# A change to a kernel

A Trainium2 kernel in raw Bass for eight cores. Each change is traced through the code before it is run; then its result is given, and at the end why.

## The inputs

From the reference program:

~~~python
D_MODEL = 1024
BATCH = 8
SEQ = 2048
DEPTH = 2
DEC_BATCH = 128
DEC_SEQ = 1
PAST_LEN = 16384
N_EVEN = (DEPTH + 1) // 2
N_ODD = DEPTH // 2
EPS = 1e-6
MEM_LEN = 256
X_HEADS = 4
X_HEAD_DIM = D_MODEL // X_HEADS
D_A = D_MODEL // 2
CONV_A_W = 31
D_B = D_MODEL // 2
POOL_WINDOWS = (2, 4, 8, 16)
MAX_POOL = 16
POOL_GROUP_DIM = D_B // len(POOL_WINDOWS)
D_C = D_MODEL // 2
C_HEADS = 4
C_HEAD_DIM = D_C // C_HEADS
CHUNK = 128
D_D = D_MODEL // 2
CONV_D_W = 3
D_FF = ((8 * D_MODEL + 3 * 256 - 1) // (3 * 256)) * 256
def setup_inputs(seed: int = 0) -> dict:
    key = jax.random.key(seed)
    ks = iter(jax.random.split(key, 40))
    f_in_even = 2 * D_A + D_B
    f_in_odd = 2 * D_C + 3 * D_D
    return {
        'x_prompt': _nrm(next(ks), (BATCH, SEQ, D_MODEL), 1.0),
        'x_sample': _nrm(next(ks), (DEC_BATCH, DEC_SEQ, D_MODEL), 1.0),
        'mem_prompt': _nrm(next(ks), (BATCH, MEM_LEN, D_MODEL), 1.0),
        'state_convA': _nrm(next(ks), (N_EVEN, DEC_BATCH, CONV_A_W - 1, D_A), 0.5),
        'state_poolB': _nrm(next(ks), (N_EVEN, DEC_BATCH, MAX_POOL - 1, D_B), 1.0),
        'state_convD': _nrm(next(ks), (N_ODD, DEC_BATCH, CONV_D_W - 1, D_D), 0.5),
        'cache_mem_k': _nrm(next(ks), (DEPTH, DEC_BATCH, MEM_LEN, X_HEADS, X_HEAD_DIM), 1.0),
        'cache_mem_v': _nrm(next(ks), (DEPTH, DEC_BATCH, MEM_LEN, X_HEADS, X_HEAD_DIM), 1.0),
        'norm_mix': 1.0 + _nrm(next(ks), (DEPTH, D_MODEL), 0.01),
        'norm_x': 1.0 + _nrm(next(ks), (DEPTH, D_MODEL), 0.01),
        'norm_ffn': 1.0 + _nrm(next(ks), (DEPTH, D_MODEL), 0.01),
        'norm_final': 1.0 + _nrm(next(ks), (D_MODEL,), 0.01),
        'w_in_even': _nrm(next(ks), (N_EVEN, D_MODEL, f_in_even), D_MODEL ** -0.5),
        'conv_a_w': _nrm(next(ks), (N_EVEN, CONV_A_W, D_A), CONV_A_W ** -0.5),
        'conv_a_b': _nrm(next(ks), (N_EVEN, D_A), 0.01),
        'ln_a_g': 1.0 + _nrm(next(ks), (N_EVEN, D_A), 0.01),
        'ln_a_b': _nrm(next(ks), (N_EVEN, D_A), 0.01),
        'pool_b_w': _nrm(next(ks), (N_EVEN, len(POOL_WINDOWS), POOL_GROUP_DIM, POOL_GROUP_DIM), POOL_GROUP_DIM ** -0.5),
        'pool_b_scale': 1.0 + _nrm(next(ks), (N_EVEN, D_B), 0.1),
        'w_out_even': _nrm(next(ks), (N_EVEN, D_A + D_B, D_MODEL), (D_A + D_B) ** -0.5),
        'w_in_odd': _nrm(next(ks), (N_ODD, D_MODEL, f_in_odd), D_MODEL ** -0.5),
        'ln_c_g': 1.0 + _nrm(next(ks), (N_ODD, D_C), 0.01),
        'ln_c_b': _nrm(next(ks), (N_ODD, D_C), 0.01),
        'ws_c': _nrm(next(ks), (N_ODD, C_HEADS, CHUNK, CHUNK), CHUNK ** -0.5),
        'bs_c': 1.0 + _nrm(next(ks), (N_ODD, C_HEADS, CHUNK), 0.01),
        'conv_d_w': _nrm(next(ks), (N_ODD, CONV_D_W, D_D), CONV_D_W ** -0.5),
        'w_out_odd': _nrm(next(ks), (N_ODD, D_C + D_D, D_MODEL), (D_C + D_D) ** -0.5),
        'wq_x': _nrm(next(ks), (DEPTH, D_MODEL, D_MODEL), D_MODEL ** -0.5),
        'wk_x': _nrm(next(ks), (DEPTH, D_MODEL, D_MODEL), D_MODEL ** -0.5),
        'wv_x': _nrm(next(ks), (DEPTH, D_MODEL, D_MODEL), D_MODEL ** -0.5),
        'wo_x': _nrm(next(ks), (DEPTH, D_MODEL, D_MODEL), D_MODEL ** -0.5),
        'w_gate': _nrm(next(ks), (DEPTH, D_MODEL, D_FF), D_MODEL ** -0.5),
        'w_up': _nrm(next(ks), (DEPTH, D_MODEL, D_FF), D_MODEL ** -0.5),
        'w_down': _nrm(next(ks), (DEPTH, D_FF, D_MODEL), D_FF ** -0.5),
    }
~~~

## The kernel

This version passes the check below. Parts that the changes do not touch are left out, as marked.

~~~python
import numpy as np
import concourse.bass as bass
import concourse.mybir as mybir
from concourse.bass_utils import run_bass_kernel_spmd
from contextlib import ExitStack
F32 = mybir.dt.float32
BF16 = mybir.dt.bfloat16
I32 = mybir.dt.int32
ALU = mybir.AluOpType
AF = mybir.ActivationFunctionType
AX = mybir.AxisListType
NCORE = 8
D = 1024
SEQ = 2048
NS = 16
DFF = 2816
EPS = 1e-6
S = "s"
PT4 = (0, 1, 2, 3)
G_MIX, G_X, G_FFN = 0, 16, 32
C_AB, C_LAG, C_LAB, C_PBS, C_LCG, C_LCB, C_DW, C_W30 = 56, 60, 64, 68, 72, 76, 80, 92
NPRM = 96
FFN = [((0, 2), (2, 2)), ((4, 3), (7, 3)), ((10, 3), (13, 3)), ((16, 3), (19, 3))]
UNITS = [(g, f, n) for g, us in enumerate(FFN) for f, n in us]
def g_first(g):
    return FFN[g][0][0]
def g_len(g):
    return sum(n for _, n in FFN[g])
# ... lines 29 to 35 stand in the diff
    "p_const", "p_raw", "p_wsf",
    "m_prm", "m_mem", "m_hist", "m_kv", "m_x", "m_rms", "m_even", "m_conv", "m_ln", "m_pool", "m_out", "m_tok", "m_kt",
    "m_q", "m_s", "m_pt", "m_o", "m_skt", "m_ss", "m_sp", "m_so", "m_sot", "m_g", "m_u", "m_d", "m_oddu", "m_v", "m_gate", "m_odd", "m_y", "m_kv1", "m_kt1",
    "a_mem", "a_stg", "a_x", "a_sq", "a_ln", "a_rstd", "a_sig", "a_zb", "a_cab", "a_csq", "a_lnt", "a_lny", "a_pooly", "a_tok", "a_kt",
    "a_q", "a_p", "a_pt", "a_o", "a_skt", "a_sexp", "a_sot", "a_silu", "a_u", "a_vr", "a_vs", "a_gc", "a_ysq", "a_yr", "a_kv1",
    "v_const", "v_prm", "v_hist", "v_h", "v_ht", "v_add", "v_zh", "v_za", "v_sconv", "v_lnt", "v_lny", "v_pool", "v_pooled", "v_zbh",
# ... lines 42 to 44 left out
class Table:
# ... lines 46 to 48 left out
        self.before = {}
        self.after = {}
# ... lines 51 to 57 left out
    def tick(self, kind, key, by=1, frees=None):
        self.n[kind] += by
        self.value[kind, key] = self.n[kind]
# ... lines 61 to 63 left out
    def land(self, kind, key):
        return self.tick(kind, key, 16)
    def bank(self, key, hold=False):
# ... lines 67 to 73 left out
        self.before[key] = self.last[b]
# ... lines 75 to 80 left out
class Engine:
# ... lines 82 to 85 left out
    def wait_ge(self, kind, key):
        self.wait_value(kind, self.t.value[kind, key] if self.e.real else self.t.value.get((kind, key), 1))
# ... lines 88 to 91 left out
    def bank(self, key, hold=False):
# ... lines 93 to 98 left out
    def then_inc(self, sem, by):
        return self
    def wait_ge(self, sem, v):
        return self
# ... lines 103 to 121 left out
def build_program():
# ... lines 123 to 127 left out
    x_p = din("x_p", [SEQ, D]); x_s = din("x_s", [NS, D]); mem = din("mem", [256, D])
# ... lines 129 to 144 left out
    with ExitStack() as es:
        T = Table()
# ... lines 147 to 150 left out
        hA = sbt("hA", [128, 8192], F32)
# ... lines 152 to 177 left out
        yS = sbt("yS", [128, 8, NS], BF16)
        rstdS = sbt("rstdS", [128, NS], F32)
        tS = sbt("tS", [128, 8, NS], F32)
        aS = [sbt("aS%d" % i, [128, 4, NS], F32) for i in range(4)]
# ... lines 182 to 187 left out
        slots = sbt("slots", [128, 12288], F32)
        WW = 11640
        W = sbt("W", [128, WW], F32)
        pb = [es.enter_context(nc.psum_tensor("pb%d" % i, [128, 512], F32)) for i in range(8)]
        def av(region, off, shape, dt):
            n = 1
            for s in shape[1:]:
                n *= s
            words = n if dt in (F32, I32) else (n + 1) // 2
            w0 = off // 4
            ap = region[0:shape[0], w0:w0 + words]
            if dt != F32:
                ap = ap.bitcast(dt)
            if len(shape) >= 3:
                names = "abcdef"[:len(shape) - 1]
                kw = {names[i]: shape[i + 1] for i in range(1, len(names))}
                ap = ap.rearrange("p (%s) -> p %s" % (" ".join(names), " ".join(names)), **kw)
            return ap
        def bf(b):
            return pb[b][:, :].bitcast(BF16)
        def bk(key):
            return pb[T.bank_of[key]]
        hT = [av(hA, 8192 * i, [128, 8, 512], BF16) for i in PT4]
        S3 = 16384
# ... lines 212 to 214 left out
        Win = av(slots, 0, [128, 8, 1536], BF16)
        Wout_e = av(slots, 24576, [128, 8, D], BF16)
        CW = av(slots, 40960, [128, 128, 32], BF16)
        ca = av(hA, S3, [128, 4, 512], F32)
        yTe = av(hA, S3 + 8192, [128, 8, 512], BF16)
# ... lines 220 to 223 left out
        za = av(W, 36080, [128, 4, 542], BF16)
        pooled = av(W, 40416, [128, 4, 512], BF16)
        csq = av(W, 40416, [128, 4, 512], BF16)
# ... lines 227 to 233 stand in the diff
        kvw = [av(x2w, 0, [128, 8, 512], BF16), av(x2w, 8192, [128, 8, 512], BF16), av(x3w, 4096, [128, 8, 512], BF16)]
        memT = av(x3w, 0, [128, 8, 256], BF16)
        stg = [av(x3w, 12288 + 2048 * i, [128, 512], F32) for i in range(2)]
        memB = av(x3w, 4096, [128, 2, D], BF16)
        xsS = av(W, 10368, [NS, D], F32)
# ... lines 239 to 243 left out
        sta = ktw[0:120, 0:1024].rearrange("p (j f) -> p j f", f=256)
        wrep = vpw[0:120, 0:256]
        stb = vpw[0:120, 256:768].rearrange("p (j f) -> p j f", f=256)
        mem1 = KT[:, :, :].rearrange("p a b -> p (a b)").rearrange("p (c f) -> p c f", f=D)
# ... lines 248 to 254 left out
        Wq = av(slots, 0, [128, 8, D], BF16)
        PT = av(slots, 16384, [128, 8, 512], BF16)
        oT = av(slots, 24576, [128, 8, 512], BF16)
        Wo = av(slots, 32768, [128, 8, D], BF16)
# ... lines 259 to 261 left out
        KV = [av(W, o, [128, 2, D], BF16) for o in (30720, 34816, 22528)]
        KTs = av(W, 22528, [128, 8, 256], BF16)
        q_tm = av(W, 26624, [NS, D], BF16)
# ... lines 265 to 275 left out
        bC = av(slots, 18432, [128, 512], F32)
        bsH = av(slots, 20480, [1, 512], BF16)
        bsL = av(slots, 21504, [1, 512], BF16)
        WD = [av(slots, 24576 + 12288 * i, [128, 8, 3, 256], BF16) for i in range(2)]
        Wout_o = av(hA, S3, [128, 8, D], BF16)
# ... lines 281 to 283 left out
        yTo = av(W, 22528, [128, 8, 512], BF16)
        gd = av(W, 30720, [128, 4, 514], F32)
        toko = [av(W, 38944 + 2048 * i, [128, 512], F32) for i in range(2)]
        gF = av(W, 30720, [128, D], F32)
        ys = [av(W, 35008, [128, D], F32), av(W, 39104, [128, D], F32), av(hA, 0, [128, D], F32), av(hA, 4096, [128, D], F32)]
        def hbuf(n, t):
            return hT[t] if n[:3] == "ffn" else hT[t % 2]
        def gcol(n):
            return {"mix0": G_MIX, "mix1": G_MIX + 8, "x0": G_X, "x1": G_X + 8, "ffn0": G_FFN, "ffn1": G_FFN + 8}[n]
        def x_ready(n, t):
            if n == "mix0":
                return "a_x", t
            o = {"x0": "m0", "ffn0": "a0", "x1": "m1", "ffn1": "a1"}.get(n)
# ... lines 297 to 310 left out
        def sp_prog(p):
            e = p.e
# ... lines 313 to 330 stand in the diff
            e.dma_start(out=o_sd[:, 0:1, :], in_=st_d[:, 1:2, :]).then_inc(*T.land("d_odd", "sd"))
            e.dma_start(out=ws00[:], in_=ws_c[0, :, 0, 0].partition_broadcast(128), allow_slow_non_contiguous=True).then_inc(*T.land("d_w00", 0))
            e.dma_start(out=bs0[:], in_=bs_c[0, :, 0].partition_broadcast(128), allow_slow_non_contiguous=True).then_inc(*T.land("d_w00", 1))
            for i, (key, dst, n) in enumerate((("sa", o_sa[:, 29, :], NS), ("sb", o_sb[:, 14, :], NS), ("pa", o_pa[:, :], 30), ("pb", o_pb[:, :], 15))):
                p.wait_ge("a_tok", key)
                e.dma_start(out=dst, in_=tok[i % 2][0:n, :]).then_inc(*T.land("d_otok%d" % (i % 2), key))
# ... lines 337 to 344 left out
            e.dma_start(out=wsf, in_=ws_c[0].rearrange("h i j -> i h j")).then_inc(*T.land("d_wsf", 0))
            e.dma_start(out=std, in_=st_d[:, :, :]).then_inc(*T.land("d_histd", 0))
            e.dma_start(out=wdrep, in_=conv_d_w[0, 0:2, :].partition_broadcast(NS)).then_inc(*T.land("d_histd", 1))
            e.dma_start(out=bsF, in_=bs_c[0].rearrange("h i -> (h i)").partition_broadcast(1)).then_inc(*T.land("d_bs", 0))
# ... lines 349 to 351 left out
            for i, (key, dst, n) in enumerate((("sc", o_sc[:, :], NS), ("sd", o_sd[:, 1, :], NS))):
                p.wait_ge("a_tok", key)
                e.dma_start(out=dst, in_=toko[i][0:n, :]).then_inc(*T.land("d_otok%d" % i, key))
# ... lines 355 to 357 left out
            e.dma_start(out=o_pd[:, :], in_=toko[0][0:2, :]).then_inc(*T.land("d_otok0", "pd"))
# ... lines 359 to 361 left out
            for t in PT4:
                sp_y(p, t)
# ... lines 364 to 377 stand in the diff
            if t:
                p.wait_ge("m_conv", (t - 1, c0 + 1))
# ... lines 380 to 385 left out
        def sp_hist(p, hf):
            cols = slice(256 * hf, 256 * hf + 256)
            if hf == 0:
                for s in (2, 3):
                    p.wait_ge("m_x", (3, s, 1))
            else:
                p.wait_ge("m_hist", ("b", 0))
            for j in range(4):
                p.e.dma_start(out=sta[:, j, :], in_=st_a[4 * j:4 * j + 4, :, cols].rearrange("n k f -> (n k) f")).then_inc(*T.land("d_hista", (hf, j)))
                p.e.dma_start(out=wrep[30 * j:30 * j + 30, :], in_=conv_a_w[0, 0:30, cols]).then_inc(*T.land("d_hista", (hf, 4 + j)))
            for j in range(2):
                p.e.dma_start(out=stb[:, j, :], in_=st_b[8 * j:8 * j + 8, :, cols].rearrange("n k f -> (n k) f")).then_inc(*T.land("d_histb", (hf, j)))
# ... lines 398 to 409 left out
        def pool_prog(p):
# ... lines 411 to 435 left out
            e.dma_start(out=poolw[:], in_=pool_b_w[0].rearrange("g c e -> c g e")).then_inc(*T.land("d_poolw", 0))
            e.dma_start(out=memB, in_=mem.rearrange("(c p) f -> p c f", p=128)).then_inc(*T.land("d_mem", 0))
# ... lines 438 to 458 left out
            p.wait_ge("d_wsf", 0)
# ... lines 460 to 472 left out
        def pool_w(p, dst, src, lo, hi, kind, key):
            src = src.rearrange("(k p) f -> p k f", p=128)
            for k0 in range(0, 8, 2):
                p.e.dma_start(out=dst[:, k0:k0 + 2, :], in_=src[:, k0:k0 + 2, lo:hi]).then_inc(*T.land(kind, key))
# ... lines 477 to 516 left out
        def pool_attn(p, l):
            if l == 0:
# ... lines 519 to 521 left out
                p.wait_ge("m_out", ("m0", 3, 7))
# ... lines 523 to 578 left out
        def pe_prog(p):
# ... lines 580 to 582 left out
            p.wait_ge("d_r1", C_W30)
            b = p.bank("prm")
            e.transpose(out=pb[b][:, 0:128], in_=R1, identity=ident_f[:]).then_inc(*T.tick("m_prm", "prm"))
            p.wait_ge("d_w4", 7)
# ... lines 587 to 589 left out
            pe_rms(p, "mix0", 0)
            p.wait_ge("d_xsmp", 0)
# ... lines 592 to 594 left out
            i.then_inc(*T.tick("m_x", S))
            pe_rms(p, "mix0", S)
# ... lines 597 to 599 left out
            pe_rms(p, "mix0", 1)
            pe_pool(p, 0)
            pe_conv(p, 0)
# ... lines 603 to 605 left out
            for t in (1, 2):
                pe_x(p, t + 1, (0, 1))
                pe_out(p, "m0", Wout_e, yTe, t - 1, (0, 4))
                pe_x(p, t + 1, (2, 3))
                pe_out(p, "m0", Wout_e, yTe, t - 1, (4, 8))
                pe_rms(p, "mix0", t + 1)
                if t == 1:
                    pe_kv(p, 2)
                pe_pool(p, t)
                pe_conv(p, t)
                pe_in(p, t + 1)
# ... lines 617 to 640 stand in the diff
            pe_v(p, 0)
            pe_u(p, 0)
            pe_chb(p, 0)
            pe_chb_sample(p)
            pe_ln(p, "c", S)
            for t in PT4:
                pe_gate(p, t)
                if t < 3:
                    pe_v(p, t + 1)
                    p.wait_ge("d_wodd", 0)
                    pe_out(p, "m1", Wout_o, yTo, t)
                    if t == 0:
                        pe_out_sample(p, "m1", Wout_o, yS)
                    pe_rms(p, *(("mix1", t + 2) if t < 2 else ("x1", 0)))
                    pe_u(p, t + 1)
                    pe_chb(p, t + 1)
                    if t == 0:
                        pe_rms(p, "x1", S)
                        pe_tok(p, "sc", lambda c: aS[1][:, c, :], NS, ("a_lny", ("c", S, 3)))
# ... lines 660 to 672 stand in the diff
                        kc = kq * 4 + k4
                        inst = e.transpose(out=pb[b][:, k4 * 128:(k4 + 1) * 128], in_=xs[i][:, kc * 128:(kc + 1) * 128], identity=ident_f[:])
                    inst.then_inc(*T.tick("m_x", (t, s, kq)))
        def pe_mem(p):
            p.wait_ge("v_const", "id")
            p.wait_ge("d_mem", 0)
# ... lines 679 to 683 left out
        def pe_rms(p, n, t):
            p.wait_ge("a_sq", (n, t))
            b = p.bank(("rms", n, t))
            if t == S:
                group(p, pb[b][:, 0:NS], [(ones_rms[:], hS[:, k, :]) for k in range(8)]).then_inc(*T.tick("m_rms", (n, t)))
            else:
                group(p, pb[b][:, :], [(ones_rms[:], hbuf(n, t)[:, k, :]) for k in range(8)]).then_inc(*T.tick("m_rms", (n, t)))
        def pe_hist(p, hf):
# ... lines 692 to 699 left out
            p.wait_ge("d_histb", (hf, 1))
# ... lines 701 to 778 left out
        def pe_conv(p, t):
            if t == 0:
                p.wait_ge("v_prm", "CW")
            for c in range(4):
                p.wait_ge("d_z4%d" % (c // 2), (t, 3, 3))
                b = p.bank(("conv", t, c))
                for q in range(8):
                    for j in range(4):
                        i = p.e.matmul(pb[b][32 * j:32 * j + 32, :], lhsT=CW[:, q * 16 + 4 * c + j, :], rhs=Z4[:, c, j, 4 * q:4 * q + 512], start=q == 0, stop=q == 7,
                                       tile_position=(0, 32 * j))
                i.then_inc(*T.tick("m_conv", (t, c)))
        def pe_pool(p, t):
            p.wait_ge("d_poolw", 0)
            for g in range(4):
                p.wait_ge("v_pooled", (t, g))
                b = p.bank(("pool", t, g))
                p.e.matmul(pb[b][:, :], lhsT=poolw[:, g, :], rhs=pooled[:, g, :], start=True, stop=True).then_inc(*T.tick("m_pool", (t, g)))
        def pe_pool_sample(p):
            p.wait_ge("v_pooled", S)
            b = p.bank("pools")
            for g in range(4):
                i = p.e.matmul(pb[b][:, g * NS:(g + 1) * NS], lhsT=poolw[:, g, :], rhs=bS[0][:, g, :], start=True, stop=True)
            i.then_inc(*T.tick("m_pool", S))
        def pe_ln(p, n, t):
            if t == S:
                p.wait_ge("a_csq", (n, S))
                b = p.bank(("lns", n))
                group(p, pb[b][:, 0:NS], [(ones_ln[:], bS[0][:, c, :]) for c in range(4)])
                group(p, pb[b][:, NS:2 * NS], [(ones_ln[:], bS[1][:, c, :]) for c in range(4)]).then_inc(*T.tick("m_ln", (n, S)))
                return
            p.wait_ge("a_csq", (t, 3))
            for k, src in (("lnm", yTe), ("lnq", csq)):
                b = p.bank((k, t))
                group(p, pb[b][:, :], [(ones_ln[:], src[:, c, :]) for c in range(4)]).then_inc(*T.tick("m_ln", (t, k)))
        def pe_out(p, n, w, src, t, part=(0, 8)):
            if part[0] == 0:
                if n == "m0":
                    p.wait_ge("d_wout", 0)
                    p.wait_ge("a_lny", (t, 3))
                    p.wait_ge("a_pooly", (t, 3))
                elif n == "m1":
                    p.wait_ge("v_yg", (t, 3))
                    p.wait_ge("v_dy", (t, 3))
                else:
                    p.wait_ge("a_o", (int(n[1]), t, 7))
            for oc in range(*part):
                b = p.bank(("out", n, t, oc))
                group(p, pb[b][:, :], [(w[:, kc, oc * 128:(oc + 1) * 128], src[:, kc, :]) for kc in range(8)]).then_inc(*T.tick("m_out", (n, t, oc)))
        def pe_out_sample(p, n, w, src):
            if n == "m0":
                p.wait_ge("a_lny", ("a", S, 3))
                p.wait_ge("a_pooly", S)
            elif n == "m1":
                p.wait_ge("v_dy", S)
            else:
                p.wait_ge("a_o", (int(n[1]), S))
            b = p.bank(("out", n, S))
            for oc in range(8):
                i = group(p, pb[b][:, oc * NS:(oc + 1) * NS], [(w[:, kc, oc * 128:(oc + 1) * 128], src[:, kc, :]) for kc in range(8)])
            i.then_inc(*T.tick("m_out", (n, S)))
        def pe_tok(p, key, srcs, nrow, after):
            p.wait_ge(*after)
            b = p.bank(("tok", key))
            for c in range(4):
                i = p.e.transpose(out=pb[b][0:nrow, c * 128:(c + 1) * 128], in_=srcs(c), identity=ident_f[:])
            i.then_inc(*T.tick("m_tok", key))
        def pe_q(p, l, t, lo, hi):
            if lo == 0:
# ... lines 847 to 853 stand in the diff
                tk = slice(s * 128, (s + 1) * 128)
                p.wait_ge("a_q", (l, t, 7))
# ... lines 856 to 874 left out
            def filler(t, part):
                if part < 2:
                    r = (4 * part, 4 * part + 4)
                    if t == 0:
                        mixer_out(r)
                    else:
                        if t == 1 and part == 0:
                            p.wait_ge("d_wo", l)
                        pe_out(p, "a%d" % l, Wo, oT, t - 1, r)
                elif t < 3:
                    pe_q(p, l, t + 1, *((0, 3), (3, 6), (6, 8))[part - 2])
# ... lines 886 to 894 stand in the diff
                scores(t, 0)
                scores(t, 1)
# ... lines 897 to 906 left out
                if t < 2:
                    pe_rms(p, "x%d" % l, t + 2)
                if t == 3:
                    pe_rms(p, "ffn%d" % l, 2)
# ... lines 911 to 919 left out
                elif t == 0:
# ... lines 921 to 924 left out
                if 0 < t < 3:
                    pe_rms(p, "ffn%d" % l, t - 1)
# ... lines 927 to 929 left out
            pe_out(p, "a%d" % l, Wo, oT, 3)
# ... lines 931 to 1014 left out
        def pe_down(p, l, g, t, part=(0, 8)):
# ... lines 1016 to 1101 left out
        def act_prog(p):
# ... lines 1103 to 1105 left out
            def rows(r0, src, n):
                e.dma_start(out=R1[r0:r0 + n, :], in_=src.rearrange("(c p) -> c p", p=128) if n <= 8 else src.rearrange("l (c p) -> (l c) p", p=128)).then_inc(*T.land("d_r1", r0))
# ... lines 1108 to 1111 left out
            for q in range(8):
                n = 4 if q < 7 else 3
                e.dma_start(out=R2[q * 16:(q + 1) * 16, 0:32 * n].rearrange("g (s c) -> g s c", c=32),
                            in_=conv_a_w[0, 4 * q:4 * q + n, :].rearrange("s (g c) -> g s c", c=32)).then_inc(*T.land("d_w4", q))
            act_x(p, 0, range(4))
            act_sq(p, "mix0", 0)
            p.wait_ge("p_const", "rms")
            act_rstd(p, "mix0", 0)
            p.wait_ge("m_x", S)
            e.activation(out=xS[:], in_=bk(("x", S))[:, 0:8 * NS].rearrange("p (a t) -> p a t", t=NS), func=AF.Copy).then_inc(*T.tick("a_x", S, frees=("x", S)))
            act_sq(p, "mix0", S)
            act_rstd(p, "mix0", S)
# ... lines 1124 to 1129 left out
            act_sq(p, "mix0", 1)
            act_rstd(p, "mix0", 1)
            act_pooly(p, 0)
            act_conv(p, 0)
# ... lines 1134 to 1136 left out
            for t in (1, 2):
                act_x(p, t + 1, (0, 1))
                act_x(p, t + 1, (2, 3))
                act_sq(p, "mix0", t + 1)
                act_rstd(p, "mix0", t + 1)
                if t == 1:
                    act_kv(p, 2)
                act_pooly(p, t)
                act_conv(p, t)
                act_in(p, t + 1)
                if t == 1:
                    act_in_sample(p)
# ... lines 1149 to 1155 stand in the diff
                i = e.activation(out=yS[:, 4 + g, :], in_=bk("pools")[:, g * NS:(g + 1) * NS], func=AF.Identity, scale=prm[:, C_PBS + g:C_PBS + g + 1])
            i.then_inc(*T.tick("a_pooly", S, frees="pools"))
# ... lines 1158 to 1169 stand in the diff
            act_u(p, 0)
            act_chb(p, 0)
            p.wait_ge("m_odd", S)
            e.activation(out=aS[3][:], in_=bk("chbs")[:, 0:64].rearrange("p (c t) -> p c t", t=NS), func=AF.Copy).then_inc(*T.tick("a_gc", S))
            act_ln_sample(p, "c", aS[1], lambda c: aS[1][:, c, :], AF.Identity, C_LCG, C_LCB, ("a_vs", "v"))
            for t in PT4:
                if t < 3:
                    act_v(p, t + 1)
                    act_sq(p, *(("mix1", t + 2) if t < 2 else ("x1", 0)))
                    act_rstd(p, *(("mix1", t + 2) if t < 2 else ("x1", 0)))
                    act_u(p, t + 1)
                    act_chb(p, t + 1)
                    if t == 0:
                        act_sq(p, "x1", S)
                        act_rstd(p, "x1", S)
                        act_tok(p, "sc", toko[0], NS)
                        act_tok(p, "sd", toko[1], NS)
# ... lines 1187 to 1193 stand in the diff
                for mc in range(2):
                    p.wait_ge("d_stg%d" % mc, (3, mc))
            for s in blocks:
                for kq in range(2):
                    p.wait_ge("m_x", (t, s, kq))
                    p.e.activation(out=xT[t][:, kq * 4:kq * 4 + 4, s * 128:(s + 1) * 128], in_=bk(("x", t, s, kq))[:, :].rearrange("p (a t) -> p a t", t=128), func=AF.Copy).then_inc(
                        *T.tick("a_x", t, frees=("x", t, s, kq)))
        def act_sq(p, n, t):
            p.wait_ge(*x_ready(n, t))
            if t == S:
                if p.norm_s is not None:
                    p.wait_ge("v_h", (p.norm_s, S))
                p.e.activation(out=hS[:], in_=xS[:], func=AF.Square).then_inc(*T.tick("a_sq", (n, S)))
                return
            after = h_free(n, t)
            if after is not None:
                p.wait_ge(*after)
            if n[:3] == "ffn" and t == 3:
                p.wait_ge("v_act", (int(n[3]), 1, 0))
            p.e.activation(out=hbuf(n, t), in_=xT[t][:], func=AF.Square).then_inc(*T.tick("a_sq", (n, t)))
        def act_rstd(p, n, t):
            r = rstdS[:] if t == S else rstd
            b = bk(("rms", n, t))
            p.wait_ge("m_rms", (n, t))
            if t == S:
                p.norm_s = n
            else:
                if p.norm is not None:
                    p.wait_ge("v_h", p.norm)
                p.norm = (n, t)
            p.e.activation(out=r, in_=b[:, 0:NS] if t == S else b[:, :], func=AF.Ln, bias=eps_t[:, 0:1], scale=1.0).then_inc(*T.tick("a_ln", (n, t), frees=("rms", n, t)))
            p.wait_ge("a_ln", (n, t))
            p.e.activation(out=r, in_=r, func=AF.Exp, scale=-0.5).then_inc(*T.tick("a_rstd", (n, t)))
# ... lines 1227 to 1235 left out
        def act_kt(p):
            p.wait_ge("m_hist", ("b", 1))
            for mc in range(2):
                p.wait_ge("m_kt", 0)
                p.e.activation(out=KT[:, :, mc * 128:(mc + 1) * 128], in_=bf(T.bank_of["kt", mc]).rearrange("p (a t) -> p a t", t=128), func=AF.Copy).then_inc(
                    *T.tick("a_kt", 0, frees=("kt", mc)))
# ... lines 1242 to 1256 left out
        def act_in(p, t):
            e = p.e
            for c in range(4):
                p.wait_ge("m_even", (t, c, "g"))
                if c or t:
                    p.wait_ge("v_za", (t, c - 1) if c else (t - 1, 3))
# ... lines 1263 to 1266 left out
                if c == 1 and t:
                    act_ln(p, t - 1)
            if t:
                act_lny(p, t - 1)
        def act_in_sample(p):
            b = bk("evs")
            p.wait_ge("m_even", S)
            p.e.activation(out=aS[2][:], in_=b[:, 64:128].rearrange("p (c t) -> p c t", t=NS), func=AF.Sigmoid).then_inc(*T.tick("a_sig", S))
            p.e.activation(out=aS[0][:], in_=b[:, 128:192].rearrange("p (c t) -> p c t", t=NS), func=AF.Copy).then_inc(*T.tick("a_zb", S, frees="evs"))
        def act_conv(p, t):
            e = p.e
            for c in range(4):
                b = bk(("conv", t, c))
                p.wait_ge("m_conv", (t, c))
                if t:
                    p.wait_ge("a_lny", (t - 1, 3))
                bias = prm[:, C_AB + c:C_AB + c + 1]
                e.activation(out=ca[:, c, :], in_=b[:, :], func=AF.Identity, bias=bias, scale=1.0).then_inc(*T.tick("a_cab", (t, c, "f"), frees=("conv", t, c)))
                e.activation(out=yTe[:, c, :], in_=b[:, :], func=AF.Identity, bias=bias, scale=1.0).then_inc(*T.tick("a_cab", (t, c), frees=("conv", t, c)))
                e.activation(out=csq[:, c, :], in_=b[:, :], func=AF.Square, bias=bias, scale=1.0).then_inc(*T.tick("a_csq", (t, c), frees=("conv", t, c)))
        def act_pooly(p, t):
            for g in range(4):
                p.wait_ge("m_pool", (t, g))
                p.e.activation(out=yTe[:, 4 + g, :], in_=bk(("pool", t, g))[:, :], func=AF.Identity, scale=prm[:, C_PBS + g:C_PBS + g + 1]).then_inc(
                    *T.tick("a_pooly", (t, g), frees=("pool", t, g)))
        def act_ln(p, t):
            e = p.e
            p.wait_ge("m_ln", (t, "lnq"))
            if t:
                p.wait_ge("v_lny", (t - 1, 3))
            b = bk(("lnm", t))
            e.activation(out=tmp1, in_=b[:, :], func=AF.Square).then_inc(*T.tick("a_lnt", (t, "m2")))
            e.activation(out=tmp2, in_=b[:, :], func=AF.Copy).then_inc(*T.tick("a_lnt", (t, "mu"), frees=("lnm", t)))
            p.wait_ge("v_lnt", t)
            e.activation(out=tmp1, in_=tmp1, func=AF.Ln, bias=eps_t[:, 0:1], scale=1.0).then_inc(*T.tick("a_lnt", (t, "ln")))
            p.wait_ge("a_lnt", (t, "ln"))
            e.activation(out=tmp1, in_=tmp1, func=AF.Exp, scale=-0.5).then_inc(*T.tick("a_lnt", (t, "rs")))
            if t == 3:
                act_lny(p, t)
        def act_lny(p, t):
            for c in range(4):
                p.wait_ge("v_lny", (t, c))
                p.e.activation(out=yTe[:, c, :], in_=ca[:, c, :], func=AF.Silu, scale=prm[:, C_LAG + c:C_LAG + c + 1], bias=prm[:, C_LAB + c:C_LAB + c + 1]).then_inc(
                    *T.tick("a_lny", (t, c)))
        def act_ln_sample(p, n, src, dst, func, gcol_, bcol, after):
# ... lines 1312 to 1327 left out
        def act_tok(p, key, stage, nrow, after=None):
            p.wait_ge("m_tok", key)
            if after is not None:
                p.wait_ge(*after)
            p.e.activation(out=stage[0:nrow, :], in_=bk(("tok", key))[0:nrow, :], func=AF.Copy).then_inc(*T.tick("a_tok", key, frees=("tok", key)))
        def act_q(p, l, t, lo, hi):
            for fc in range(lo, hi):
                p.wait_ge("m_q", (l, t, fc))
# ... lines 1336 to 1342 stand in the diff
                r = s % 2
                p.wait_ge("v_max", (l, t, s))
                if s >= 2 or t:
                    p.wait_ge("v_pn", (l, t, s - 2) if s >= 2 else (l, t - 1, s + 2))
                elif l:
                    p.wait_ge("d_ov0", 0)
                else:
                    p.wait_ge("d_otok0", "pa")
                    p.wait_ge("d_otok1", "pb")
# ... lines 1352 to 1358 left out
            def filler(t, part):
                if part >= 2:
                    if t < 3:
# ... lines 1362 to 1373 stand in the diff
                next(sample, None)
                transposed(t, 0)
# ... lines 1376 to 1378 left out
                if norm is not None:
                    act_sq(p, *norm)
# ... lines 1381 to 1384 left out
                if norm is not None:
                    act_rstd(p, *norm)
# ... lines 1387 to 1391 left out
                if 0 < t < 3:
                    act_sq(p, "ffn%d" % l, t - 1)
# ... lines 1394 to 1397 left out
                if 0 < t < 3:
                    act_rstd(p, "ffn%d" % l, t - 1)
# ... lines 1400 to 1404 left out
            act_sq(p, "ffn%d" % l, 3)
            act_rstd(p, "ffn%d" % l, 3)
# ... lines 1407 to 1443 left out
        def act_silu(p, l, f, t):
# ... lines 1445 to 1450 left out
            p.e.activation(out=silu_buf(p), in_=bk(("g", l, f, t))[:, :], func=AF.Silu).then_inc(*T.tick("a_silu", (l, f, t), frees=("g", l, f, t)))
            p.before.append((l, f, t))
        def act_silu_sample(p, l, u):
# ... lines 1454 to 1457 left out
            p.e.activation(out=sgS[:, 0:n, :], in_=bk(("gus", l, u))[:, 0:n * NS].rearrange("p (c t) -> p c t", t=NS), func=AF.Silu).then_inc(*T.tick("a_silu", (l, u, S)))
# ... lines 1459 to 1479 left out
        def act_y(p):
            e = p.e
            def rstd_y(i):
# ... lines 1483 to 1488 left out
                e.activation(out=m[0:n, 3:4], in_=m[0:n, 2:3], func=AF.Ln, bias=eps_t[0:n, 0:1], scale=1.0 / D).then_inc(*T.tick("a_yr", (t, s, "ln")))
# ... lines 1490 to 1507 left out
        def act_uv_sample(p):
            b = bk("uvs")
            p.wait_ge("m_oddu", S)
            p.e.activation(out=aS[0][:], in_=b[:, 0:64].rearrange("p (c t) -> p c t", t=NS), func=AF.Copy).then_inc(*T.tick("a_vs", "u"))
            p.e.activation(out=aS[1][:], in_=b[:, 64:128].rearrange("p (c t) -> p c t", t=NS), func=AF.Copy).then_inc(*T.tick("a_vs", "v", frees="uvs"))
# ... lines 1513 to 1531 left out
        def dve_prog(p):
# ... lines 1533 to 1535 left out
            e.tensor_tensor(out=mask32, in0=ident_f[:, 0:32], in1=ident_f[:, 32:64], op=ALU.add).then_inc(*T.tick("v_const", "m1"))
# ... lines 1537 to 1539 left out
            p.wait_ge("m_prm", "prm")
            e.tensor_copy(out=prm[:], in_=bk("prm")[:, 0:NPRM]).then_inc(*T.tick("v_prm", "prm", frees="prm"))
            p.wait_ge("v_prm", "prm")
# ... lines 1543 to 1549 stand in the diff
            p.wait_ge("p_const", "all")
            e.tensor_copy(out=invc[:], in_=ii).then_inc(*T.tick("v_const", "ii"))
            p.wait_ge("v_const", "ii")
# ... lines 1553 to 1556 left out
            dve_h(p, "mix0", 1)
            dve_in(p, 1)
            for t in (1, 2):
                dve_out(p, "m0", t - 1)
                dve_h(p, "mix0", t + 1)
# ... lines 1562 to 1579 stand in the diff
            p.wait_ge("d_bs", 0)
            p.wait_ge("m_u", (0, len(UNITS) - 1, S))
            e.tensor_copy(out=bsH, in_=bsF).then_inc(*T.tick("v_const", "bsH"))
# ... lines 1583 to 1587 left out
            p.wait_ge("d_w00", 1)
# ... lines 1589 to 1592 left out
            for t in PT4:
                for h in range(4):
                    p.wait_ge("m_gate", (t, h))
                    p.wait_ge("a_u", (t, h))
                    e.tensor_tensor(out=yTo[:, h, :], in0=u_sb[:, h, :], in1=bk(("gate", t, h))[:, :], op=ALU.mult).then_inc(*T.tick("v_yg", (t, h), frees=("gate", t, h)))
                if t < 3:
                    dve_v(p, t + 1)
                    dve_out(p, "m1", t)
                    if t == 0:
                        dve_out_sample(p, "m1")
                    dve_h(p, *(("mix1", t + 2) if t < 2 else ("x1", 0)))
                    dve_chb(p, t + 1)
                    if t == 0:
                        dve_h(p, "x1", S)
            dve_h(p, "x1", 1)
            dve_attn(p, 1)
            dve_ffn(p, 1)
        def dve_h(p, n, t):
            e = p.e
            p.wait_ge("a_rstd", (n, t))
            g0 = gcol(n)
            if t == S:
                e.tensor_tensor(out=tS[:], in0=xS[:], in1=rstdS[:].unsqueeze(1).to_broadcast([128, 8, NS]), op=ALU.mult).then_inc(*T.tick("v_ht", n))
                p.wait_ge("v_ht", n)
                e.tensor_tensor(out=hS[:], in0=tS[:], in1=prm[:, g0:g0 + 8].unsqueeze(2).to_broadcast([128, 8, NS]), op=ALU.mult).then_inc(
                    *T.tick("v_h", (n, S)))
                return
            dst = hbuf(n, t)
            for k in range(8):
                i = e.scalar_tensor_tensor(out=dst[:, k, :], in0=xT[t][:, k, :], scalar=prm[:, g0 + k:g0 + k + 1], in1=rstd, op0=ALU.mult, op1=ALU.mult)
            i.then_inc(*T.tick("v_h", (n, t)))
        def dve_out(p, n, t, part=(0, 8)):
            for oc in range(*part):
                p.wait_ge("m_out", (n, t, oc))
                p.e.tensor_tensor(out=xT[t][:, oc, :], in0=xT[t][:, oc, :], in1=bk(("out", n, t, oc))[:, :], op=ALU.add).then_inc(
                    *T.tick("v_add", (n, t), frees=("out", n, t, oc)))
# ... lines 1629 to 1632 left out
        def dve_in(p, t):
# ... lines 1634 to 1640 left out
            for c in range(4):
# ... lines 1642 to 1645 left out
                e.tensor_tensor(out=za[:, c, 30:542], in0=b[:, :], in1=tmp0, op=ALU.mult).then_inc(*T.tick("v_za", (t, c), frees=("ev", t, c, "a")))
# ... lines 1647 to 1654 left out
            p.wait_ge("v_za", (t, 3))
# ... lines 1656 to 1662 left out
        def dve_lnvar(p, t):
            p.wait_ge("a_lnt", (t, "m2"))
            p.e.tensor_tensor(out=tmp1, in0=bk(("lnq", t))[:, :], in1=tmp1, op=ALU.subtract).then_inc(*T.tick("v_lnt", t, frees=("lnq", t)))
# ... lines 1666 to 1671 left out
        def dve_pool(p, t, g):
# ... lines 1673 to 1689 left out
            if t == 0:
                n = win - 1
                i.then_inc(*T.tick("v_pool", (t, g, "p")))
                e.tensor_tensor(out=aS[2][:, 0, 0:n], in0=cur[:, 15:15 + n], in1=invc[:, 0:n], op=ALU.mult).then_inc(*T.tick("v_pool", (t, g, "f")))
# ... lines 1694 to 1696 left out
        def dve_hist(p, hf):
            e = p.e
            cs = slice(2 * hf, 2 * hf + 2)
            p.wait_ge("d_hista", (hf, 7))
# ... lines 1701 to 1706 left out
        def dve_side(p):
# ... lines 1708 to 1717 left out
            p.wait_ge("d_histd", 1)
# ... lines 1719 to 1726 left out
            e.tensor_copy(out=histD[:], in_=bk("histD")[:, 0:64].rearrange("p (c t) -> p c t", t=NS)).then_inc(*T.tick("v_hist", "D", frees="histD"))
            yield
        def dve_in_sample(p):
# ... lines 1730 to 1732 left out
            e.tensor_tensor(out=aS[1][:], in0=b[:, 0:64].rearrange("p (c t) -> p c t", t=NS), in1=aS[2][:], op=ALU.mult).then_inc(*T.tick("v_za", S, frees="evs"))
            p.wait_ge("v_za", S)
            e.tensor_tensor(out=aS[3][:], in0=aS[1][:], in1=prm[:, C_W30:C_W30 + 4].unsqueeze(2).to_broadcast([128, 4, NS]), op=ALU.mult).then_inc(*T.tick("v_sconv", "w"))
        def dve_sconv(p):
            p.wait_ge("v_sconv", "w")
            p.wait_ge("v_hist", ("B", 1))
            p.e.tensor_tensor(out=aS[3][:], in0=aS[3][:], in1=histA[:], op=ALU.add).then_inc(*T.tick("v_sconv", S))
# ... lines 1740 to 1747 left out
        def dve_pool_sample(p):
            e = p.e
            p.wait_ge("m_ln", ("a", S))
            p.wait_ge("a_zb", S)
            e.tensor_tensor(out=aS[2][:], in0=histB[:], in1=aS[0][:], op=ALU.add).then_inc(*T.tick("v_pool", S))
            p.wait_ge("v_pool", S)
            for g in range(4):
                i = e.scalar_tensor_tensor(out=bS[0][:, g, :], in0=aS[2][:, g, :], scalar=1.0 / (2 << g), in1=aS[0][:, g, :], op0=ALU.mult, op1=ALU.subtract)
            i.then_inc(*T.tick("v_pooled", S))
# ... lines 1757 to 1828 left out
        def dve_attn_sample(p, l):
# ... lines 1830 to 1832 left out
            else:
                p.wait_ge("d_otok0", "pd")
                p.wait_ge("d_otok1", "sd")
# ... lines 1836 to 1881 left out
        def dve_down(p, l, g, t, part=(0, 8)):
# ... lines 1883 to 1974 left out
        def dve_chb(p, t):
# ... lines 1976 to 1980 left out
            for c in range(4):
# ... lines 1982 to 1992 left out
                e.tensor_tensor(out=yTo[:, 4 + c, :], in0=tmp1, in1=bk(("od", t, c, "b"))[:, :], op=ALU.mult).then_inc(*T.tick("v_dy", (t, c), frees=("od", t, c, "b")))
# ... lines 1994 to 1996 left out
        def dve_odd_sample(p):
# ... lines 1998 to 2000 left out
            e.tensor_tensor(out=aS[2][:], in0=aS[3][:], in1=b[:, 64:128].rearrange("p (c t) -> p c t", t=NS), op=ALU.mult).then_inc(*T.tick("v_gd", S))
            p.wait_ge("v_gd", S)
            e.tensor_tensor(out=tS[:, 4:8, :], in0=aS[2][:], in1=prm[:, C_DW + 8:C_DW + 12].unsqueeze(2).to_broadcast([128, 4, NS]), op=ALU.mult).then_inc(*T.tick("v_dc", S))
# ... lines 2004 to 2006 left out
            e.tensor_tensor(out=yS[:, 4:8, :], in0=tS[:, 4:8, :], in1=b[:, 128:192].rearrange("p (c t) -> p c t", t=NS), op=ALU.mult).then_inc(*T.tick("v_dy", "sd", frees="chbs"))
            dve_ln_sample(p, "c", aS[1])
            p.wait_ge("a_lny", ("c", S, 3))
            e.tensor_tensor(out=tS[:, 0:4, :], in0=aS[1][:], in1=ws00[:].unsqueeze(2).to_broadcast([128, 4, NS]), op=ALU.mult).then_inc(*T.tick("v_sg", 0))
# ... lines 2011 to 2013 left out
            e.tensor_tensor(out=yS[:, 0:4, :], in0=aS[0][:], in1=tS[:, 0:4, :], op=ALU.mult).then_inc(*T.tick("v_dy", S))
# ... lines 2015 to 2019 left out
        T.sem = {k: es.enter_context(nc.semaphore(k)) for k in SEMS}
# ... lines 2021 to 2080 left out
~~~

## The check

Each version is built for the chip and then run in the instruction-level simulator with its race detector on. The run must end, and the outputs must be finite and agree with the reference within bounds. A version can fail by a data race, a semaphore race, a deadlock, NaN or inf, wrong values, a read of memory that it has not written, or a refusal by the build. The simulator fills memory that was never written with NaN and refuses most reads of bytes that still belong to an earlier tile.

## Change 1, to the kernel above

~~~diff
--- before.py
+++ after.py
@@ -29,7 +29,7 @@
 KVH = [(0, 0), (0, 1), (1, 0), (1, 1)]
 KVBUF = (0, 1, 2, 2)
 SEMS = [
-    "d_r1", "d_w4", "d_mem", "d_wsf", "d_bs", "d_w00", "d_poolw", "d_hista", "d_histb", "d_histd", "d_xs0", "d_xs1", "d_xs2", "d_xs3", "d_xsmp",
+    "d_r1", "d_w4", "d_mem", "d_wsf", "d_bs", "d_w00", "d_poolw", "d_hista", "d_histb", "d_histd", "d_xs0", "d_xs1", "d_xs2", "d_xs3", "d_xs4", "d_xsmp",
     "d_win0", "d_win1", "d_wout", "d_kvw0", "d_kvw1", "d_kvw2", "d_stg0", "d_stg1", "d_kre", "d_vre", "d_z40", "d_z41", "d_mem1", "d_kvq0", "d_kvq1", "d_stg2", "d_wq", "d_wo",
     "d_kv0", "d_kv1", "d_kv2", "d_gu0", "d_gu1", "d_dn0", "d_dn1", "d_oc", "d_od0", "d_od1", "d_wodd", "d_gc",
     "d_otok0", "d_otok1", "d_ov0", "d_oy0", "d_oy1", "d_oy2", "d_oy3", "d_gf", "d_odd",
@@ -227,7 +227,7 @@
         tmp2 = av(W, 44512, [128, 512], F32)
         ktw = KT[:, :, :].rearrange("p a b -> p (a b)").bitcast(F32)
         vpw = Vp[:, :, :].rearrange("p a b -> p (a b)").bitcast(F32)
-        xs = [ktw, vpw, av(slots, 40960, [128, D], F32), av(slots, 45056, [128, D], F32)]
+        xs = [ktw, vpw] + [av(hA, o, [128, D], F32) for o in (S3, S3 + 4096, S3 + 8192, S3 + 12288, 8192, 12288)]
         tok = [av(W, 14336 + 2048 * i, [128, 512], F32) for i in range(2)]
         x2w = xT[2][:, :, :].rearrange("p a b -> p (a b)")
         x3w = xT[3][:, :, :].rearrange("p a b -> p (a b)")
@@ -313,18 +313,21 @@
             for s in range(4):
                 sp_x(p, 0, s)
             e.dma_start(out=xsS, in_=x_s[:, :]).then_inc(*T.land("d_xsmp", 0))
+            p.wait_ge("d_win0", 2)
+            for s in range(4):
+                sp_x(p, 1, s)
             for t in PT4:
-                if t < 3:
-                    sp_x(p, t + 1, 0)
-                    sp_x(p, t + 1, 1)
-                else:
+                if t == 3:
                     sp_hist(p, 0)
                 for half in range(2):
                     sp_z4(p, t, half)
-                if t < 3:
+                if 0 < t < 3:
                     sp_x(p, t + 1, 2)
                     sp_x(p, t + 1, 3)
-                else:
+                if t < 2:
+                    sp_x(p, t + 2, 0)
+                    sp_x(p, t + 2, 1)
+                if t == 3:
                     sp_hist(p, 1)
             e.dma_start(out=o_sa[:, 0:29, :], in_=st_a[:, 1:30, :]).then_inc(*T.land("d_odd", "sa"))
             e.dma_start(out=o_sb[:, 0:14, :], in_=st_b[:, 1:15, :]).then_inc(*T.land("d_odd", "sb"))
@@ -364,14 +367,16 @@
             for kind in ("d_stg0", "d_stg1", "d_stg2", "d_otok0", "d_otok1", "d_ov0", "d_oy0", "d_oy1", "d_oy2", "d_oy3", "d_odd"):
                 p.wait_value(kind, T.n[kind])
         def xbuf(t, s):
-            return s if t == 0 else s % 2
+            return 4 * t + s if t < 2 else s % 2
+        def xsem(t, s):
+            return "d_xs%d" % (2 + t if t < 2 else s % 2)
         def sp_x(p, t, s):
             i = xbuf(t, s)
-            if s >= 2 and t:
-                p.wait_ge("m_x", (t, s - 2, 1))
-            elif t:
-                p.wait_ge("m_x", (t - 1, s if t == 1 else s + 2, 1))
-            p.e.dma_start(out=xs[i], in_=x_p[t * 512 + s * 128:t * 512 + (s + 1) * 128, :]).then_inc(*T.land("d_xs%d" % i, (t, s)))
+            if t == 2 and s < 2:
+                p.wait_ge("m_x", (0, s, 1))
+            elif t > 1:
+                p.wait_ge("m_x", (t, s - 2, 1) if s >= 2 else (t - 1, s + 2, 1))
+            p.e.dma_start(out=xs[i], in_=x_p[t * 512 + s * 128:t * 512 + (s + 1) * 128, :]).then_inc(*T.land(xsem(t, s), (t, s)))
         def sp_z4(p, t, half):
             c0 = 2 * half
             p.wait_ge("v_za", (t, c0 + 1))
@@ -617,24 +622,27 @@
                 if t == 1:
                     pe_in_sample(p)
                     pe_kv(p, 3)
+            pe_rms(p, "x0", 0)
+            pe_out(p, "m0", Wout_e, yTe, 2)
             pe_hist(p, 0)
-            pe_rms(p, "x0", 0)
-            pe_out(p, "m0", Wout_e, yTe, 2, (0, 4))
-            pe_hist(p, 1)
-            pe_out(p, "m0", Wout_e, yTe, 2, (4, 8))
-            pe_ln(p, "a", S)
             pe_pool(p, 3)
             pe_pool_sample(p)
             pe_conv(p, 3)
+            pe_hist(p, 1)
             pe_rms(p, "x0", 1)
-            pe_out_sample(p, "m0", Wout_e, yS)
-            pe_rms(p, "x0", S)
             pe_tok(p, "sa", lambda c: aS[1][:, c, :], NS, ("v_za", S))
+            pe_ln(p, "a", S)
             pe_tok(p, "sb", lambda c: aS[0][:, c, :], NS, ("a_zb", S))
             pe_tok(p, "pa", lambda c: zaP[:, c, :], 30, ("v_zh", 3))
             pe_tok(p, "pb", lambda c: zb[:, c, 512:527], 15, ("a_zb", (3, 3)))
+            p.wait_ge("d_wq", 0)
+            pe_q(p, 0, 0, 0, 3)
+            pe_out_sample(p, "m0", Wout_e, yS)
+            pe_ln(p, "a", 3)
+            pe_q(p, 0, 0, 3, 5)
             pe_kt(p)
-            pe_attn(p, 0, lambda part: pe_out(p, "m0", Wout_e, yTe, 3, part), lambda: pe_ln(p, "a", 3))
+            pe_rms(p, "x0", S)
+            pe_attn(p, 0, lambda part: pe_out(p, "m0", Wout_e, yTe, 3, part))
             pe_ffn(p, 0)
             p.wait_ge("d_oc", 0)
             pe_uv_sample(p)
@@ -660,13 +668,13 @@
                         pe_tok(p, "sd", lambda c: aS[2][:, c, :], NS, ("v_gd", S))
             pe_rms(p, "x1", 1)
             pe_tok(p, "pd", lambda c: gd[:, c, 512:514], 2, ("v_gd", (3, 3)))
-            pe_attn(p, 1, lambda part: pe_out(p, "m1", Wout_o, yTo, 3, part), lambda: None)
+            pe_attn(p, 1, lambda part: pe_out(p, "m1", Wout_o, yTo, 3, part))
             pe_ffn(p, 1)
         def pe_x(p, t, blocks):
             e = p.e
             for s in blocks:
                 i = xbuf(t, s)
-                p.wait_ge("d_xs%d" % i, (t, s))
+                p.wait_ge(xsem(t, s), (t, s if t > 1 else 3))
                 for kq in range(2):
                     b = p.bank(("x", t, s, kq))
                     for k4 in range(4):
@@ -847,7 +855,7 @@
                 p.wait_ge("v_h", ("x%d" % l, t))
             for fc in range(lo, hi):
                 proj(p, ("q", l, t, fc), lambda kc: Wq[:, kc, fc * 128:(fc + 1) * 128], hT[t % 2]).then_inc(*T.tick("m_q", (l, t, fc)))
-        def pe_attn(p, l, mixer_out, ln_last):
+        def pe_attn(p, l, mixer_out):
             e = p.e
             sample = pe_attn_sample(p, l)
             def scores(t, s):
@@ -886,9 +894,7 @@
                 else:
                     pe_gu(p, l, 0, part - 2)
             p.wait_ge("d_wq", l)
-            pe_q(p, l, 0, 0, 3)
-            ln_last()
-            pe_q(p, l, 0, 3, 8)
+            pe_q(p, l, 0, 5 if l == 0 else 0, 8)
             p.wait_ge("v_h", ("x%d" % l, S))
             proj_sample(p, ("qs", l), [lambda kc, f0=f0: Wq[:, kc, f0:f0 + 128] for f0 in range(0, 1024, 128)]).then_inc(*T.tick("m_q", (l, S)))
             for t in PT4:
@@ -1149,7 +1155,6 @@
                     act_kv(p, 3)
             act_sq(p, "x0", 0)
             act_rstd(p, "x0", 0)
-            act_ln_sample(p, "a", aS[3], lambda c: yS[:, c, :], AF.Silu, C_LAG, C_LAB, ("v_sconv", S))
             act_pooly(p, 3)
             p.wait_ge("m_pool", S)
             for g in range(4):
@@ -1158,12 +1163,18 @@
             act_conv(p, 3)
             act_sq(p, "x0", 1)
             act_rstd(p, "x0", 1)
+            act_tok(p, "sa", tok[0], NS)
+            act_ln_sample(p, "a", aS[3], lambda c: yS[:, c, :], AF.Silu, C_LAG, C_LAB, ("v_sconv", S))
+            act_tok(p, "sb", tok[1], NS)
+            act_tok(p, "pa", tok[0], 30, ("d_otok0", "sa"))
+            act_tok(p, "pb", tok[1], 15, ("d_otok1", "sb"))
+            act_q(p, 0, 0, 0, 3)
             act_sq(p, "x0", S)
+            act_ln(p, 3)
+            act_q(p, 0, 0, 3, 5)
+            act_kt(p)
             act_rstd(p, "x0", S)
-            for i, (key, n) in enumerate((("sa", NS), ("sb", NS), ("pa", 30), ("pb", 15))):
-                act_tok(p, key, tok[i % 2], n, (None, None, ("d_otok0", "sa"), ("d_otok1", "sb"))[i])
-            act_kt(p)
-            act_attn(p, 0, lambda: act_ln(p, 3))
+            act_attn(p, 0)
             act_ffn(p, 0)
             act_uv_sample(p)
             act_v(p, 0)
@@ -1187,7 +1198,7 @@
             act_sq(p, "x1", 1)
             act_rstd(p, "x1", 1)
             act_tok(p, "pd", toko[0], 2, ("d_otok0", "sc"))
-            act_attn(p, 1, lambda: None)
+            act_attn(p, 1)
             act_ffn(p, 1)
         def act_x(p, t, blocks):
             if t == 3:
@@ -1336,7 +1347,7 @@
                 if l and t == 0 and fc == 0:
                     p.wait_ge("v_yg", (3, 3))
                 p.e.activation(out=qT[:, fc, :], in_=bk(("q", l, t, fc))[:, :], func=AF.Identity, scale=0.0625).then_inc(*T.tick("a_q", (l, t, fc), frees=("q", l, t, fc)))
-        def act_attn(p, l, ln_last):
+        def act_attn(p, l):
             e = p.e
             sample = act_attn_sample(p, l)
             def probs(t, s):
@@ -1362,12 +1373,10 @@
                         act_q(p, l, t + 1, *((0, 3), (3, 6), (6, 8))[part - 2])
                     else:
                         act_silu(p, l, 0, part - 2)
-            act_q(p, l, 0, 0, 3)
-            act_q(p, l, 0, 3, 8)
+            act_q(p, l, 0, 5 if l == 0 else 0, 8)
             p.wait_ge("m_q", (l, S))
             e.activation(out=qS[:], in_=bk(("qs", l))[:, 0:8 * NS].rearrange("p (a t) -> p a t", t=NS), func=AF.Identity, scale=0.0625).then_inc(
                 *T.tick("a_q", (l, S), frees=("qs", l)))
-            ln_last()
             for t in PT4:
                 probs(t, 0)
                 probs(t, 1)
@@ -1543,7 +1552,6 @@
             dve_h(p, "mix0", 0)
             p.wait_ge("m_prm", "w4")
             p.wait_ge("v_const", "m3")
-            p.wait_ge("m_x", (0, 3, 1))
             e.tensor_tensor(out=CW, in0=bk("w4")[:, 0:128].unsqueeze(2).to_broadcast([128, 128, 32]), in1=mask32.unsqueeze(1).to_broadcast([128, 128, 32]),
                             op=ALU.mult).then_inc(*T.tick("v_prm", "CW", frees="w4"))
             dve_h(p, "mix0", S)
@@ -1562,18 +1570,17 @@
                 dve_in(p, t + 1)
                 if t == 1:
                     dve_in_sample(p)
+            dve_h(p, "x0", 0)
+            dve_out(p, "m0", 2)
             dve_hist(p, 0)
-            dve_h(p, "x0", 0)
-            dve_out(p, "m0", 2, (0, 4))
+            dve_pool_sample(p)
             dve_hist(p, 1)
             dve_sconv(p)
-            dve_out(p, "m0", 2, (4, 8))
+            dve_h(p, "x0", 1)
             dve_ln_sample(p, "a", aS[3])
-            dve_pool_sample(p)
-            dve_h(p, "x0", 1)
             dve_out_sample(p, "m0")
+            dve_lnvar(p, 3)
             dve_h(p, "x0", S)
-            dve_lnvar(p, 3)
             dve_lny(p, 3, range(4))
             dve_attn(p, 0)
             dve_ffn(p, 0)
~~~

### Trace

**1. The hunks, in order.**
- SEMS: adds the name `d_xs4`.
- `xs`: eight buffers. These are `ktw`, `vpw`, and six in `hA` at bytes 16384, 20480, 24576, 28672, 8192 and 12288. The two in `slots` at 40960 and 45056 go.
- `sp_prog`: waits `d_win0` key 2 and loads all of x tile 1 ahead of the loop.
- `xbuf`, `xsem`, `sp_x`: tile 0 on `d_xs2`, tile 1 on `d_xs3`, later tiles on `d_xs0` and `d_xs1`.
- `pe_prog`: reorders the stretch between mixer 0 and attention 0. `pe_pool_sample` now stands before `pe_ln(p, "a", S)`; five q groups move out of `pe_attn`.
- `pe_x`: waits `xsem` with block 3's value for tiles 0 and 1.
- `pe_attn`, `act_attn`: lose `ln_last`; q starts at 5 for layer 0.
- `act_prog`: the sample layer norm moves behind `act_conv(p, 3)`; toks, q and ln are reordered.
- `dve_prog`: the `m_x` wait before `CW` goes. `dve_pool_sample` now stands between `dve_hist(p, 0)` and `dve_hist(p, 1)`; `dve_ln_sample` comes later.

**2. x buffers in `hA`.** `hA` is 8192 words, or 32768 bytes. The last pieces end at 28672 + 4096 = 32768 and 12288 + 4096 = 16384, so all fit.
- `hT[0]` is bytes 0 to 8192, which no piece touches, so `act_sq(p, "mix0", 0)` is clear of the loads.
- `hT[1]` is bytes 8192 to 16384, the same as `xs[6]` and `xs[7]`. Its first writer is `act_sq(p, "mix0", 1)`, which waits `"a_x", t`. Each of those copies waited `m_x`, so the transposes have read the buffers.
- `ca` (16384 to 24576) and `yTe` (24576 to 32768) are written by `act_conv(p, 0)` and `act_pooly(p, 0)`. ScalarE issues both after that same wait.

Other early users of `hA`, if any, stand in left-out lines.

**3. x semaphores.** Four loads of tile 0 share `d_xs2`. The Trainium skill on DMA warns that with two DMAs in flight on one semaphore, an intermediate count does not tell which has landed. Is an intermediate count awaited? `p.wait_ge(xsem(t, s), (t, s if t > 1 else 3))` asks for the fourth landing, 64, so every load is in. `d_xs3` works the same way.

On `d_xs0` the landings are (2,0), (2,2), (3,0), (3,2), at 16, 32, 48, 64. Block (2,2) is issued only after `m_x` (2,0,1), which PE raises after its own wait for 16. One load is in flight at a time. `d_xs4` has no user in the diff, which harms nothing. The landings behind `d_win0` key 2 are left out.

**4. `CW` without the `m_x` wait.** `CW` covers `slots` bytes 40960 to 49152, formerly the bytes of `xs[2]` and `xs[3]`. No x load goes there now, and `Wout_e` ends at 24576 + 16384 = 40960. The removed wait guarded an overlap that no longer exists.

**5. `pe_pool_sample` against `dve_pool_sample`.** PE's new order is `pe_rms x0 0`, `pe_out m0 2`, `pe_hist 0`, `pe_pool 3`, `pe_pool_sample`, `pe_conv 3`, `pe_hist 1`, `pe_rms x0 1`, tok sa, `pe_ln(p, "a", S)`.

`pe_pool_sample` begins with `p.wait_ge("v_pooled", S)`. The only printed tick of that key ends `dve_pool_sample`: `i.then_inc(*T.tick("v_pooled", S))`.

That function has no hunk of its own. It begins with `p.wait_ge("m_ln", ("a", S))`, then `p.wait_ge("a_zb", S)`. The first wait exists because `bS[0]` holds an input of the sample layer norm sums, which `pe_ln` reads, and `dve_pool_sample` overwrites it.

Who raises `m_ln` ("a", S)? Only `pe_ln(p, "a", S)` does, which in PE's order comes after `pe_pool_sample`. Formerly `pe_ln(p, "a", S)` stood before `pe_pool_sample`, and the pair was satisfiable.

**6. Could earlier ticks satisfy either wait?** Semaphore values are cumulative, so this is tested with numbers.
- `m_ln`: `pe_ln` ticks twice per tile ("lnm", "lnq"). Tiles 0 to 2 give 6, and ("a", S) is the seventh. Tile 3's two come later on PE, in `pe_ln(p, "a", 3)`. DVE needs 7 and finds at most 6.
- `v_pooled`: four per tile for tiles 0 to 3 give 16, and S is 17. The tile ticks come before the S tick on DVE, so PE needs 17 and finds at most 16. `pe_pool(p, 3)` waits only for keys (3, g) and passes.

Should a left-out line have added ticks of another key to either counter, the recorded value would rise with them, because `tick` stores the running count for each key.

**7. A second edge of the same cycle.** Even with PE past its wait, `pe_ln(p, "a", S)` waits `a_csq` ("a", S) from `act_ln_sample`, which is given `("v_sconv", S)` as its `after`. `dve_sconv` ticks `v_sconv` S, and DVE now issues it after `dve_pool_sample`. So DVE waits for a result that depends on its own later instruction. ScalarE is stopped too: `act_prog` waits `m_pool` S before `act_conv(p, 3)`, and that tick belongs to `pe_pool_sample`.

Does any engine reorder around this? The Trainium skill's TensorE page allows only LDWEIGHTS to be pulled ahead and keeps MATMULs in program order; it gives VectorE and ScalarE strict FIFO queues. Both waits stand in program order, so neither engine reaches the tick the other needs.

**8. `histB` in the same move.** `dve_pool_sample` reads all four columns of `histB`, but it now runs before `dve_hist(p, 1)`, which handles columns 2 and 3 through `cs`. The `v_hist` ("B", 1) wait sits in `dve_sconv`, which is later. This would be a read before the second half is written, but the instruction never starts.

**9. q moved early.** `act_q(p, 0, 0, 0, 3)` follows `act_tok` "pb", whose `m_tok` wait implies all earlier PE reads are done, including conv 3 and hist 1. `pe_q` keeps its own wait on `v_h` ("x0", 0). The place of `qT` is left out. The q ranges 0 to 3, 3 to 5 and 5 to 8 agree between PE and ScalarE.

**10. Weighing.** The x buffers, their semaphores and `CW` close. The cycle of step 5 does not: PE holds at `v_pooled` S, DVE holds at `m_ln` ("a", S), and each tick lies behind the other's wait on every schedule. The early `histB` read ranks second because it stands behind the blocked wait. The forecast is that the program stops in the mixer 0 tail with PE, DVE and ScalarE waiting for ever.

Verdict before the run: it deadlocks (chance of passing: 3 in 100).

### Result

The version deadlocked.

~~~text
DeadlockException: Deadlock detected!
simulate(): machine quiescent with 5 timeline(s) still parked — deadlock:
  Core 0: PE waits for DVE, DVE waits for PE.
  Core 0: PE is stuck at I-1929 (EventSemaphore, just before kernel.py:808): v_pooled (Sem232) is 16 and must be >= 17. DVE I-16296 (TensorScalarPtr, kernel.py:1762) would add 1, but comes 6 instructions after I-16290, where DVE is stuck.
  Core 0: DVE is stuck at I-16290 (EventSemaphore, just before kernel.py:1759): m_ln (Sem166) is 6 and must be >= 7. PE I-2109 (Matmult, kernel.py:582) would add 1, but comes 180 instructions after I-1929, where PE is stuck; 3 more instructions would add to it.
  Core 0: PL is stuck at I-18988 (EventSemaphore, just before kernel.py:500): m_hist (Sem160) is 2 and must be >= 4. PE I-2078 (Matmult, kernel.py:706) would add 1, but comes 149 instructions after I-1929, where PE is stuck; 2 more instructions would add to it.
  Core 0: SP is stuck at I-243 (EventSemaphore, just before kernel.py:339): a_tok (Sem203) is 0 and must be >= 1. ACT I-14153 (Activation, kernel.py:1343) would add 1, but comes 30 instructions after I-14123, where ACT is stuck; 6 more instructions would add to it.
  Core 0: ACT is stuck at I-14123 (EventSemaphore, just before kernel.py:1161): m_pool (Sem167) is 16 and must be >= 17. PE I-1934 (Matmult, kernel.py:808) would add 1, but comes 5 instructions after I-1929, where PE is stuck.
~~~

## Trying a fix

Steps 5 to 7 found the printed cycle: PE needs `v_pooled` 17 and has 16, DVE needs `m_ln` 7 and has 6. The repair restores sums before pooling on PE, DVE and ScalarE, which also settles step 8. The same slip recurs: `act_ln(p, 3)` calls `act_lny`, which waits `v_lny`; DVE's `dve_lny` follows `dve_h` x0 S, whose `a_rstd` ScalarE issues later.

~~~diff
--- before.py
+++ after.py
@@ -627,5 +627,4 @@
             pe_hist(p, 0)
             pe_pool(p, 3)
-            pe_pool_sample(p)
             pe_conv(p, 3)
             pe_hist(p, 1)
@@ -633,4 +632,5 @@
             pe_tok(p, "sa", lambda c: aS[1][:, c, :], NS, ("v_za", S))
             pe_ln(p, "a", S)
+            pe_pool_sample(p)
             pe_tok(p, "sb", lambda c: aS[0][:, c, :], NS, ("a_zb", S))
             pe_tok(p, "pa", lambda c: zaP[:, c, :], 30, ("v_zh", 3))
@@ -1157,8 +1157,4 @@
             act_rstd(p, "x0", 0)
             act_pooly(p, 3)
-            p.wait_ge("m_pool", S)
-            for g in range(4):
-                i = e.activation(out=yS[:, 4 + g, :], in_=bk("pools")[:, g * NS:(g + 1) * NS], func=AF.Identity, scale=prm[:, C_PBS + g:C_PBS + g + 1])
-            i.then_inc(*T.tick("a_pooly", S, frees="pools"))
             act_conv(p, 3)
             act_sq(p, "x0", 1)
@@ -1166,4 +1162,8 @@
             act_tok(p, "sa", tok[0], NS)
             act_ln_sample(p, "a", aS[3], lambda c: yS[:, c, :], AF.Silu, C_LAG, C_LAB, ("v_sconv", S))
+            p.wait_ge("m_pool", S)
+            for g in range(4):
+                i = e.activation(out=yS[:, 4 + g, :], in_=bk("pools")[:, g * NS:(g + 1) * NS], func=AF.Identity, scale=prm[:, C_PBS + g:C_PBS + g + 1])
+            i.then_inc(*T.tick("a_pooly", S, frees="pools"))
             act_tok(p, "sb", tok[1], NS)
             act_tok(p, "pa", tok[0], 30, ("d_otok0", "sa"))
@@ -1574,13 +1574,13 @@
             dve_out(p, "m0", 2)
             dve_hist(p, 0)
-            dve_pool_sample(p)
             dve_hist(p, 1)
             dve_sconv(p)
             dve_h(p, "x0", 1)
             dve_ln_sample(p, "a", aS[3])
+            dve_pool_sample(p)
             dve_out_sample(p, "m0")
             dve_lnvar(p, 3)
+            dve_lny(p, 3, range(4))
             dve_h(p, "x0", S)
-            dve_lny(p, 3, range(4))
             dve_attn(p, 0)
             dve_ffn(p, 0)
~~~

PE now raises `m_ln` ("a", S) before it waits for `v_pooled` S, and ScalarE asks for `m_pool` S only after its sample layer norm. DVE finishes `dve_lny` before it asks for the x0 S rstd, so both cycles open. The counts stay 7 and 17. The risks are the left-out bank rotation, the place of `qT` and the Pool loads behind `d_wq`, which the first stop may have hidden. They weigh moderately against a pass. Chance of passing: 77 in 100.

The patched version passed the check.

The pass confirms that the patched order ends with correct outputs; the patched version was not run on a chip. It cures the fault and keeps every wait. It gives up the early sample pooling, so its `m_pool` wait now stands before `act_tok` "sb". The `dve_lny` half of the try guesses at left-out lines, and no run tested that swap alone. Moving x0 S's `pe_rms` and `act_rstd` before the last `pe_ln` and `act_ln` would be another way to open that second cycle alone; it was not run.

## Why change 1 failed

The rule comes from the code: on engines that run in program order, the only supplier of a wait may not stand behind another wait that depends on it. Before the change, each engine had the sample layer norm ahead of the sample pooling, and that order protected these lines. The Trainium skill keeps MATMULs in program order and VectorE strictly FIFO, so a chip would hang too (not run).

The tail of tile 3 falls under the same rule, but that second cycle is likely rather than shown, because the body of `dve_lny` is left out and the failing run stopped earlier. Before the change, `act_rstd(p, "x0", S)` stood ahead of `act_ln(p, 3)`.

The trace in hindsight. The forecast was right, by the real cause. Steps 5 and 6 decided it, and step 7 foretold ACT's stop at `m_pool`.

The trace missed the likely second cycle between `act_lny(p, 3)` inside `act_ln(p, 3)` on ACT and `dve_h(p, "x0", S)` ahead of `dve_lny` on DVE; step 10 names only the `histB` read as standing behind the first.

Step 8's early read of `histB` was never reached; the patched version does not have it, since `dve_pool_sample(p)` follows `dve_hist(p, 1)` and `dve_sconv(p)` there. Step 6's allowance for left-out ticks is settled by the printed counters. Steps 2, 3 and 9 left other users of `hA`, the `d_win0` landings and the place of `qT` to left-out lines. The deadlock tested none of these to the end; the patched version keeps all three parts of the change and passed.

To carry over. When a change reorders blocks on several in-order engines, list every wait in each moved block, those inside the functions it calls included, with the ticks that can satisfy it. Check that no wait has a tick it needs behind a wait that depends on it. Go on through the whole moved stretch after the first cycle is found, since it can hide another.
